# Start-up order of a hybrid SSD/NSA/retention block kernel: row statistics and small projection moved later in the weight stream, first evacuation deferred, PSUM banks redistributed

A Trainium2 kernel in Tile, reviewed for correctness before it was run.

## The reference

~~~python
import jax, jax.numpy as jnp
from jax import lax
import numpy as np
D_MODEL = 2048
BATCH = 1
SEQ = 256
DEPTH = 1
P_DIM = 256
EPS = 1e-6
NEG = -1e30
BRANCH_WIDTH = 2048
N_BRANCH = 3
A_INNER = BRANCH_WIDTH
A_HEAD_DIM = 64
A_HEADS = A_INNER // A_HEAD_DIM
A_GROUPS = 8
A_STATE = 128
A_CONV = 4
A_CONV_CH = A_INNER + 2 * A_GROUPS * A_STATE
A_CHUNK = 128
B_HEADS = 16
B_KV_HEADS = 4
B_HEAD_DIM = BRANCH_WIDTH // B_HEADS
B_KV_DIM = B_KV_HEADS * B_HEAD_DIM
CMP_LEN = 32
CMP_STRIDE = 16
CMP_HIDDEN = 256
SEL_LEN = 64
SEL_TOPK = 16
SEL_LOCAL = 2
WINDOW = 512
Q_BLOCK = 128
C_HEADS = 8
C_HEAD_DIM = BRANCH_WIDTH // C_HEADS
C_CHUNK = 128
ROPE_BASE = 10000.0
IN_SIZES = (
    A_INNER, A_INNER, A_GROUPS * A_STATE, A_GROUPS * A_STATE, A_HEADS,
    BRANCH_WIDTH, B_KV_DIM, B_KV_DIM, B_KV_DIM, B_KV_DIM, B_KV_DIM, B_KV_DIM, 3 * B_HEADS, BRANCH_WIDTH,
    BRANCH_WIDTH, BRANCH_WIDTH, BRANCH_WIDTH, BRANCH_WIDTH,
    N_BRANCH * D_MODEL,
)
IN_DIM = sum(IN_SIZES)
kernel_name = 'hybrid_ssd_nsa_retention_block'
def rms_norm(x, gain=None):
    xf = x.astype(jnp.float32)
    y = xf * lax.rsqrt(jnp.mean(xf * xf, axis=-1, keepdims=True) + EPS)
    if gain is not None:
        y = y * gain.astype(jnp.float32)
    return y.astype(x.dtype)
def masked_softmax(s, mask):
    s = jnp.where(mask, s.astype(jnp.float32), NEG)
    return jax.nn.softmax(s, axis=-1) * mask
def causal_dwconv(u, w, b):
    k, c = w.shape
    y = lax.conv_general_dilated(u, w[:, None, :].astype(u.dtype), window_strides=(1,),
                                 padding=[(k - 1, 0)], dimension_numbers=('NWC', 'WIO', 'NWC'),
                                 feature_group_count=c)
    return y + b.astype(u.dtype)
def ssd_mixer(xs, z, bm, cm, dt, conv_w, conv_b, dt_bias, a_log, d_skip, norm_w):
    b, L, _ = xs.shape
    xbc = jax.nn.silu(causal_dwconv(jnp.concatenate([xs, bm, cm], axis=-1), conv_w, conv_b))
    xs, bm, cm = jnp.split(xbc, [A_INNER, A_INNER + A_GROUPS * A_STATE], axis=-1)
    dt = jax.nn.softplus((dt + dt_bias).astype(jnp.float32))
    a = -jnp.exp(a_log.astype(jnp.float32)) * dt
    nc, r = L // A_CHUNK, A_HEADS // A_GROUPS
    xh = xs.reshape(b, nc, A_CHUNK, A_GROUPS, r, A_HEAD_DIM)
    xdt = xh * dt.reshape(b, nc, A_CHUNK, A_GROUPS, r, 1).astype(xh.dtype)
    bm = bm.reshape(b, nc, A_CHUNK, A_GROUPS, A_STATE)
    cm = cm.reshape(b, nc, A_CHUNK, A_GROUPS, A_STATE)
    a_cs = jnp.cumsum(a.reshape(b, nc, A_CHUNK, A_GROUPS, r), axis=2)
    causal = jnp.tril(jnp.ones((A_CHUNK, A_CHUNK), dtype=bool))[None, None, :, :, None, None]
    seg = a_cs[:, :, :, None] - a_cs[:, :, None, :]
    decay = jnp.exp(jnp.where(causal, seg, -jnp.inf))
    cb = jnp.einsum('bclgn,bcsgn->bclsg', cm, bm)
    y_diag = jnp.einsum('bclsg,bclsgr,bcsgrp->bclgrp', cb, decay, xdt)
    decay_end = jnp.exp(a_cs[:, :, -1:] - a_cs)
    states = jnp.einsum('bclgn,bclgr,bclgrp->bcgrpn', bm, decay_end, xdt)
    chunk_decay = jnp.exp(a_cs[:, :, -1])
    def step(hs, inp):
        s_c, d_c = inp
        return hs * d_c[..., None, None] + s_c, hs
    h0 = jnp.zeros((b, A_GROUPS, r, A_HEAD_DIM, A_STATE), jnp.float32)
    _, prev = lax.scan(step, h0, (states.astype(jnp.float32).swapaxes(0, 1), chunk_decay.swapaxes(0, 1)))
    prev = prev.swapaxes(0, 1)
    y_off = jnp.einsum('bclgn,bcgrpn,bclgr->bclgrp', cm, prev, jnp.exp(a_cs))
    y = y_diag + y_off + xh * d_skip.reshape(A_GROUPS, r, 1)
    y = y.reshape(b, L, A_INNER).astype(xs.dtype)
    return rms_norm(y * jax.nn.silu(z), norm_w)
def compress(kv, pe, w1, w2):
    b, L, hk, d = kv.shape
    n_cmp = (L - CMP_LEN) // CMP_STRIDE + 1
    idx = np.arange(n_cmp)[:, None] * CMP_STRIDE + np.arange(CMP_LEN)[None, :]
    blocks = kv[:, idx] + pe[:, None, :]
    blocks = blocks.transpose(0, 1, 3, 2, 4).reshape(b, n_cmp, hk, CMP_LEN * d)
    return jax.nn.silu(blocks @ w1) @ w2
def nsa_mixer(q, kc, vc, ks, vs, kw, vw, gates, z, cmp_pe, cmp_w1, cmp_w2):
    b, L, _ = q.shape
    r = B_HEADS // B_KV_HEADS
    scale = B_HEAD_DIM ** -0.5
    q = q.reshape(b, L, B_KV_HEADS, r, B_HEAD_DIM)
    kvs = (b, L, B_KV_HEADS, B_HEAD_DIM)
    kc, vc, ks, vs, kw, vw = [t.reshape(kvs) for t in (kc, vc, ks, vs, kw, vw)]
    kc = compress(kc, cmp_pe[0], cmp_w1[0], cmp_w2[0])
    vc = compress(vc, cmp_pe[1], cmp_w1[1], cmp_w2[1])
    n_cmp, n_sel = kc.shape[1], L // SEL_LEN
    top_k = min(SEL_TOPK, n_sel)
    cmp_end = np.arange(n_cmp) * CMP_STRIDE + CMP_LEN - 1
    ci, sj = np.arange(n_cmp)[:, None], np.arange(n_sel)[None, :]
    overlap = jnp.asarray(((ci * CMP_STRIDE < (sj + 1) * SEL_LEN) &
                           (ci * CMP_STRIDE + CMP_LEN > sj * SEL_LEN)).astype(np.float32))
    pad = jnp.zeros((b, WINDOW, B_KV_HEADS, B_HEAD_DIM), kw.dtype)
    kw_p = jnp.concatenate([pad, kw], axis=1)
    vw_p = jnp.concatenate([pad, vw], axis=1)
    gates = jax.nn.sigmoid(gates.astype(jnp.float32)).reshape(b, L, B_KV_HEADS, r, 3)
    bidx = jnp.arange(b)[:, None, None, None]
    hidx = jnp.arange(B_KV_HEADS)[None, None, :, None]
    blk = jnp.arange(n_sel)
    def block(i):
        s0 = i * Q_BLOCK
        qb = lax.dynamic_slice_in_dim(q, s0, Q_BLOCK, axis=1)
        t = s0 + jnp.arange(Q_BLOCK)
        s_c = jnp.einsum('btgrd,bngd->bgrtn', qb, kc) * scale
        p_c = masked_softmax(s_c, cmp_end[None, :] <= t[:, None])
        o_c = jnp.einsum('bgrtn,bngd->btgrd', p_c.astype(vc.dtype), vc)
        imp = jnp.einsum('bgrtn,nj->btgj', p_c, overlap)
        cur = t // SEL_LEN
        eligible = blk[None, :] * SEL_LEN <= t[:, None]
        dist = cur[:, None] - blk[None, :]
        forced = (blk[None, :] == 0) | ((dist >= 0) & (dist < SEL_LOCAL))
        imp = jnp.where(forced[None, :, None, :], jnp.inf,
                        jnp.where(eligible[None, :, None, :], imp, -jnp.inf))
        top_val, top_idx = lax.top_k(imp, top_k)
        tok = (top_idx[..., None] * SEL_LEN + jnp.arange(SEL_LEN)).reshape(b, Q_BLOCK, B_KV_HEADS, top_k * SEL_LEN)
        tok_ok = jnp.repeat(top_val > -jnp.inf, SEL_LEN, axis=-1) & (tok <= t[None, :, None, None])
        k_sel = ks[bidx, tok, hidx]
        v_sel = vs[bidx, tok, hidx]
        s_s = jnp.einsum('btgrd,btgsd->btgrs', qb, k_sel) * scale
        p_s = masked_softmax(s_s, tok_ok[:, :, :, None, :])
        o_s = jnp.einsum('btgrs,btgsd->btgrd', p_s.astype(v_sel.dtype), v_sel)
        kwb = lax.dynamic_slice_in_dim(kw_p, s0, WINDOW + Q_BLOCK, axis=1)
        vwb = lax.dynamic_slice_in_dim(vw_p, s0, WINDOW + Q_BLOCK, axis=1)
        kpos = s0 - WINDOW + jnp.arange(WINDOW + Q_BLOCK)
        m_w = (kpos[None, :] <= t[:, None]) & (kpos[None, :] > t[:, None] - WINDOW) & (kpos[None, :] >= 0)
        s_w = jnp.einsum('btgrd,bsgd->bgrts', qb, kwb) * scale
        p_w = masked_softmax(s_w, m_w)
        o_w = jnp.einsum('bgrts,bsgd->btgrd', p_w.astype(vwb.dtype), vwb)
        gb = lax.dynamic_slice_in_dim(gates, s0, Q_BLOCK, axis=1)
        o = gb[..., 0:1] * o_c + gb[..., 1:2] * o_s + gb[..., 2:3] * o_w
        return o.astype(q.dtype)
    out = lax.map(block, jnp.arange(L // Q_BLOCK))
    out = out.transpose(1, 0, 2, 3, 4, 5).reshape(b, L, BRANCH_WIDTH)
    return out * jax.nn.silu(z)
def rotary(x, pos):
    d = x.shape[-1]
    inv = ROPE_BASE ** (-jnp.arange(0, d, 2, dtype=jnp.float32) / d)
    ang = pos.astype(jnp.float32)[:, None] * inv[None, :]
    cos = jnp.cos(ang)[None, :, None, :]
    sin = jnp.sin(ang)[None, :, None, :]
    xf = x.astype(jnp.float32)
    x1, x2 = xf[..., 0::2], xf[..., 1::2]
    out = jnp.stack([x1 * cos - x2 * sin, x1 * sin + x2 * cos], axis=-1).reshape(x.shape)
    return out.astype(x.dtype)
def retention_mixer(q, k, v, z, gn_w):
    b, L, _ = q.shape
    H, d, T = C_HEADS, C_HEAD_DIM, C_CHUNK
    nc = L // T
    pos = jnp.arange(L)
    q = rotary(q.reshape(b, L, H, d), pos).reshape(b, nc, T, H, d)
    k = (rotary(k.reshape(b, L, H, d), pos) * (d ** -0.5)).reshape(b, nc, T, H, d)
    v = v.reshape(b, nc, T, H, d)
    log_g = jnp.log1p(-jnp.exp2(-5.0 - jnp.arange(H, dtype=jnp.float32)))
    i = jnp.arange(T, dtype=jnp.float32)
    diff = i[:, None] - i[None, :]
    dmat = jnp.where(diff >= 0, jnp.exp(log_g[:, None, None] * jnp.maximum(diff, 0.0)), 0.0)
    s = jnp.einsum('bcihd,bcjhd->bchij', q, k) * dmat
    inner = jnp.einsum('bchij,bcjhe->bcihe', s.astype(v.dtype), v)
    zeta = jnp.exp(log_g[:, None] * (T - 1 - i)[None, :])
    kv = jnp.einsum('bcjhd,hj,bcjhe->bchde', k, zeta, v).astype(jnp.float32)
    chunk_decay = jnp.exp(log_g * T)
    def step(R, kv_c):
        return R * chunk_decay[:, None, None] + kv_c, R
    _, r_prev = lax.scan(step, jnp.zeros((b, H, d, d), jnp.float32), kv.swapaxes(0, 1))
    r_prev = r_prev.swapaxes(0, 1)
    xi = jnp.exp(log_g[:, None] * (i + 1.0)[None, :])
    cross = jnp.einsum('bcihd,hi,bchde->bcihe', q, xi, r_prev)
    o = (inner + cross).reshape(b, L, H, d).astype(jnp.float32)
    mu = jnp.mean(o, axis=-1, keepdims=True)
    var = jnp.mean(jnp.square(o - mu), axis=-1, keepdims=True)
    o = ((o - mu) * lax.rsqrt(var + EPS)).reshape(b, L, H * d) * gn_w.astype(jnp.float32)
    return (jax.nn.silu(z.astype(jnp.float32)) * o).astype(z.dtype)
def setup_inputs(seed: int = 0) -> dict:
    key = jax.random.key(seed)
    kk = jax.random.split(key, 21)
    f32 = jnp.float32
    def nrm(k, shape, fan_in):
        return jax.random.normal(k, shape, f32) * (fan_in ** -0.5)
    def gain(k, shape):
        return 1.0 + 0.02 * jax.random.normal(k, shape, f32)
    dt0 = jnp.exp(jax.random.uniform(kk[7], (DEPTH, A_HEADS), f32, np.log(1e-3), np.log(1e-1)))
    return {
        'x': jax.random.normal(kk[0], (BATCH, SEQ, D_MODEL), f32),
        'p': jax.random.normal(kk[1], (DEPTH, BATCH, SEQ, P_DIM), f32),
        'norm_pre': gain(kk[2], (DEPTH, D_MODEL)),
        'norm_post': gain(kk[3], (DEPTH, D_MODEL)),
        'w_in': nrm(kk[4], (DEPTH, D_MODEL, IN_DIM), D_MODEL),
        'conv_w': nrm(kk[5], (DEPTH, A_CONV, A_CONV_CH), A_CONV),
        'conv_b': 0.01 * jax.random.normal(kk[6], (DEPTH, A_CONV_CH), f32),
        'dt_bias': dt0 + jnp.log(-jnp.expm1(-dt0)),
        'a_log': jnp.log(jax.random.uniform(kk[8], (DEPTH, A_HEADS), f32, 1.0, 16.0)),
        'd_skip': gain(kk[9], (DEPTH, A_HEADS)),
        'ssm_norm': gain(kk[10], (DEPTH, A_INNER)),
        'cmp_pe': 0.02 * jax.random.normal(kk[11], (DEPTH, 2, CMP_LEN, B_HEAD_DIM), f32),
        'cmp_w1': nrm(kk[12], (DEPTH, 2, CMP_LEN * B_HEAD_DIM, CMP_HIDDEN), CMP_LEN * B_HEAD_DIM),
        'cmp_w2': nrm(kk[13], (DEPTH, 2, CMP_HIDDEN, B_HEAD_DIM), CMP_HIDDEN),
        'ret_norm': gain(kk[14], (DEPTH, BRANCH_WIDTH)),
        'w_branch': nrm(kk[15], (DEPTH, N_BRANCH, BRANCH_WIDTH, D_MODEL), BRANCH_WIDTH),
        'w_out': nrm(kk[16], (DEPTH, D_MODEL, D_MODEL), D_MODEL),
        'ple_proj': nrm(kk[17], (DEPTH, P_DIM, D_MODEL), P_DIM),
        'ple_gate': nrm(kk[18], (DEPTH, D_MODEL, D_MODEL), D_MODEL),
        'ple_norm': gain(kk[19], (DEPTH, D_MODEL)),
    }
def reference(x, p, norm_pre, norm_post, w_in, conv_w, conv_b, dt_bias, a_log, d_skip,
              ssm_norm, cmp_pe, cmp_w1, cmp_w2, ret_norm, w_branch, w_out,
              ple_proj, ple_gate, ple_norm):
    b, L, _ = x.shape
    offsets = np.cumsum(IN_SIZES)[:-1].tolist()
    for i in range(DEPTH):
        h = rms_norm(x, norm_pre[i])
        (xa, za, ba, ca, dta, qb, kcb, vcb, ksb, vsb, kwb, vwb, gb, zb,
         qc, kc, vc, zc, gm) = jnp.split(h @ w_in[i], offsets, axis=-1)
        ya = ssd_mixer(xa, za, ba, ca, dta, conv_w[i], conv_b[i], dt_bias[i], a_log[i], d_skip[i], ssm_norm[i])
        yb = nsa_mixer(qb, kcb, vcb, ksb, vsb, kwb, vwb, gb, zb, cmp_pe[i], cmp_w1[i], cmp_w2[i])
        yc = retention_mixer(qc, kc, vc, zc, ret_norm[i])
        u = jnp.einsum('bsjw,jwd->bsjd', jnp.stack([ya, yb, yc], axis=2), w_branch[i])
        gates = jax.nn.sigmoid(gm.astype(jnp.float32)).reshape(b, L, N_BRANCH, D_MODEL)
        merged = jnp.sum(gates * u, axis=2).astype(x.dtype)
        x = x + rms_norm(merged @ w_out[i], norm_post[i])
        e = p[i] @ ple_proj[i]
        g = jax.nn.sigmoid((rms_norm(x) @ ple_gate[i]).astype(jnp.float32)).astype(x.dtype)
        x = x + rms_norm(g * e, ple_norm[i])
    return x
_first_inputs = setup_inputs
def setup_inputs(seed=0):
    import zlib
    import numpy as np
    out = dict(_first_inputs(seed))
    spreads = {}
    factors = {'norm_pre': 2.703,
     'norm_post': 77.464,
     'conv_b': 49.147,
     'd_skip': 200.0,
     'ssm_norm': 200.0,
     'cmp_pe': 200.0,
     'ret_norm': 158.932,
     'ple_norm': 82.917,
     'cmp_w1': 3.46,
     'cmp_w2': 3.071}
    for name, (base, spread) in spreads.items():
        noise = np.random.default_rng([zlib.crc32(name.encode()), seed]).standard_normal(out[name].shape)
        drawn = base * np.exp(spread * noise) if base else spread * noise
        out[name] = __import__('jax').numpy.asarray(drawn.astype(out[name].dtype))
    for name, factor in factors.items():
        out[name] = (out[name] * factor).astype(out[name].dtype)
    return out
_narrow_inputs = setup_inputs
def setup_inputs(seed=0):
    out = dict(_narrow_inputs(seed))
    wider = {'norm_post': 4.48, 'd_skip': 8.37, 'ssm_norm': 7.68, 'ret_norm': 5.23, 'ple_norm': 4.48}
    for name, times in wider.items():
        mean = out[name].mean()
        out[name] = (mean + times * (out[name] - mean)).astype(out[name].dtype)
    return out
_drawn_inputs = setup_inputs
def setup_inputs(seed=0):
    import zlib
    import numpy as np
    out = dict(_drawn_inputs(seed))
    spreads = {}
    factors = {}
    for name, (base, spread) in spreads.items():
        noise = np.random.default_rng([zlib.crc32(name.encode()), seed]).standard_normal(out[name].shape)
        drawn = base * np.exp(spread * noise) if base else spread * noise
        out[name] = __import__('jax').numpy.asarray(drawn.astype(out[name].dtype))
    for name, factor in factors.items():
        out[name] = (out[name] * factor).astype(out[name].dtype)
    return out
~~~

## The kernel before

This version passed the check below.

Parts that the change does not touch are left out, as marked.

~~~python
from contextlib import ExitStack
import numpy as np
import concourse.bass as bass
import concourse.tile as tile
from concourse import mybir
F32 = mybir.dt.float32
F32R = mybir.dt.float32r
AF = mybir.ActivationFunctionType
ALU = mybir.AluOpType
AX = mybir.AxisListType
P = 128
D = 2048
KT = D // P
T = 256
EPS = 1e-6
NEG = -1e30
CH = 512
OFF = dict(xa=0, za=2048, ba=4096, ca=5120, dta=6144, q=6176, kc=8224, vc=8736, ks=9248, vs=9760,
           kw=10272, vw=10784, gb=11296, zb=11344, qc=13392, kcc=15440, vcc=17488, zc=19536, gm=21584)
def plan():
    s = []
    def add(kind, n):
        s.extend(((kind, n), j) for j in range(4))
    def mix(a, b):
        for j in range(4):
            s.append((a, j))
            s.append((b, j))
    for kind, cnt in (("ba", 2), ("ca", 2), ("xa", 4), ("za", 4)):
        for n in range(cnt):
            add(kind, n)
            if kind == "ba" and n == 0:
                s.append((("sm", 0), 0))
    for n in range(4):
        add("gmA", n)
        add("wA", n)
    add("kc", 0)
    add("vc", 0)
    mix(("ks", 0), ("cmp", 0))
    mix(("vs", 0), ("cmp", 1))
    add("kw", 0)
    add("vw", 0)
    for n in range(4):
        add("q", n)
        add("zb", n)
    add("gmB", 0)
    add("qc", 0)
    for n in range(4):
        if n:
            add("gmB", n)
        add("wB", n)
    for n in range(4):
        if n:
            add("qc", n)
        add("kcc", n)
        add("vcc", n)
    for n in range(4):
        add("zc", n)
    for n in range(4):
        add("gmC", n)
    for n in range(4):
        add("wC", n)
    for n in range(4):
        add("wo", n)
    s.append((("pp", 0), 0))
    s.append((("pp", 0), 1))
    for n in range(4):
        add("pg", n)
    return s
class K:
    pass
def build(ctx, tc, I, out, LA=3, SA=2, HB=4, WARM=9):
    nc = tc.nc
    ST = plan()
    NP = len(ST)
    SM = ST.index((("sm", 0), 0))
    const = ctx.enter_context(tc.tile_pool(name="const", bufs=1))
    big = ctx.enter_context(tc.tile_pool(name="big", bufs=1))
    stream = ctx.enter_context(tc.tile_pool(name="stream", bufs=1))
    work = ctx.enter_context(tc.tile_pool(name="work", bufs=1))
    psum = ctx.enter_context(tc.tile_pool(name="psum", bufs=1, space=bass.MemoryType.PSUM))
    _n = [0]
    def nm(x):
        _n[0] += 1
        return f"{x}_{_n[0]}"
    def W(tag, shape, bufs=2, dt=F32):
        return work.tile(shape, dt, name=nm(tag), tag=tag, bufs=bufs)
    def BIG(tag, shape, dt=F32):
        return big.tile(shape, dt, name=nm(tag), tag=tag, bufs=1)
    def PS(tag, shape, bufs):
        return psum.tile(shape, F32, name=nm(tag), tag=tag, bufs=bufs)
    def mmbank():
        return PS("mm", [P, CH], 3)
    def tpbank(shape):
        return PS("tp", shape, 2)
    def bgbank(shape):
        return PS("bg", shape, 3)
    nodep = mybir.DependencyInfo(mybir.DependencyClass.NoSync, mybir.DependencyReason.DATA)
    class Chain:
        def __init__(self):
            self.last = None
        def mm(self, o, lhsT, rhs, start, stop):
            i = nc.tensor.matmul(o, lhsT, rhs, start=start, stop=stop)
            ins = getattr(i, "ins", i)
            if self.last is not None:
                tc.add_manual_dep(ins, self.last, nodep, reason="accumulation groups of a bank in order")
            self.last = ins.name
    def mm1(o, lhsT, rhs):
        nc.tensor.matmul(o, lhsT, rhs, start=True, stop=True)
    cst = const.tile([P, I["cst"].shape[1]], F32, name="cst")
    vec = const.tile([P, I["vec"].shape[1]], F32, name="vec")
    npre = const.tile([P, KT], F32, name="npre")
    nc.scalar.dma_start(npre, I["npre"])
    CP = K()
    o = 0
    for n, shp in CST:
        w = int(np.prod(shp))
        ap = cst[:, o:o + w]
        if len(shp) == 2:
            ap = ap.rearrange("p (a b) -> p a b", a=shp[0])
        setattr(CP, n, ap)
        o += w
    V = K()
    o = 0
    for n, shp in VEC:
        w = int(np.prod(shp))
        ap = vec[:, o:o + w]
        if len(shp) == 2:
            ap = ap.rearrange("p (a b) -> p a b", a=shp[0])
        elif len(shp) == 3:
            ap = ap.rearrange("p (a b c) -> p a b c", a=shp[0], b=shp[1])
        setattr(V, n, ap)
        o += w
    ident = CP.ident
    mhalf = const.tile([P, 1], F32, name="mhalf")
    nc.vector.memset(mhalf, -0.5)
    ones = const.tile([P, 1], F32, name="ones")
    nc.vector.memset(ones, 1.0)
    ld = const.tile([P, 1], F32, name="ld")
    nc.scalar.activation(ld, ones, AF.Copy)
    def rsqrt(dst, src, n):
        w = src.shape[-1]
        t = W("rs", [P, w], 2)
        nc.vector.tensor_scalar(t, src, 1.0 / n, EPS, ALU.mult, ALU.add)
        nc.gpsimd.tensor_tensor(out=dst, in0=t, in1=mhalf.to_broadcast([P, w]), op=ALU.pow)
    def tr(dst, src, k=P):
        nc.tensor.transpose(dst, src, ident[0:k, 0:k])
    raw = {}
    spl = {}
    def load(s):
        if ST[s][0][0] == "sm":
            raw[s] = stream.tile([P, KT, 80], F32, name=nm("raw"), tag="raw", bufs=3)
            nc.sync.dma_start(raw[s], I["ws"])
            return
        raw[s] = stream.tile([P, 4 * CH], F32, name=nm("raw"), tag="raw", bufs=3)
        if s < 4:
            return
        nc.sync.dma_start(raw[s], I["wst"][s if s < SM else s - 1])
    def split(s):
        if ST[s][0][0] == "sm":
            hi, lo = BIG("mg", [P, 2, KT, 80], F32R), None
            hi, lo = hi[:, 0], hi[:, 1]
            nc.scalar.activation(hi, raw[s], AF.Copy)
            nc.vector.tensor_sub(lo, raw[s], hi.bitcast(F32))
            spl[s] = (hi, lo)
            del raw[s]
            return
        hs, ls = [], []
        for h in range(2):
            hi = stream.tile([P, 2 * CH], F32R, name=nm("hi"), tag="hi", bufs=HB)
            lo = stream.tile([P, 2 * CH], F32R, name=nm("lo"), tag="lo", bufs=HB)
            hs.append(hi)
            ls.append(lo)
            if s >= 4:
                r = raw[s][:, h * 2 * CH:(h + 1) * 2 * CH]
                nc.scalar.activation(hi, r, AF.Copy)
                nc.vector.tensor_sub(lo, r, hi.bitcast(F32))
        spl[s] = (hs, ls)
        if s >= 4:
            del raw[s]
    xh = BIG("xh", [P, KT, T], F32R)
    xl = BIG("xl", [P, KT, T], F32R)
    xtr = BIG("yh", [P, KT, T])
    xn = BIG("y", [P, 2, D])
    xj = BIG("yl", [P, 2, D])
    ssx = const.tile([P, 2], F32, name="ssx")
    wz = W("u1", [P, CH], 2, mybir.dt.bfloat16)
    nc.vector.memset(wz, 0.0)
    wps = bgbank([P, CH])
    for i in range(WARM):
        nc.tensor.matmul(wps, wz[:, 0:P], wz, start=True, stop=True)
    def first(q):
        load(q)
        step = 1 if q == 0 else 2
        for k in range(0, 4, step):
            kk = slice(4 * q + k, 4 * q + k + step)
            nc.sync.dma_start(xtr[:, kk, :], I["xT"][:, kk, :])
            nc.sync.dma_start(raw[q][:, k * CH:(k + step) * CH], I["wst"][q][:, k * CH:(k + step) * CH])
    def first_split(q):
        split(q)
        hs, ls = spl[q]
        for k in range(4):
            kk = 4 * q + k
            nc.scalar.activation(xh[:, kk, :], xtr[:, kk, :], AF.Copy, scale=npre[:, kk:kk + 1])
            nc.vector.scalar_tensor_tensor(xl[:, kk, :], xtr[:, kk, :], npre[:, kk:kk + 1], xh[:, kk, :].bitcast(F32),
                                           ALU.mult, ALU.subtract)
            r = raw[q][:, k * CH:(k + 1) * CH]
            hi = hs[k // 2][:, (k % 2) * CH:(k % 2 + 1) * CH]
            nc.scalar.activation(hi, r, AF.Copy)
            nc.vector.tensor_sub(ls[k // 2][:, (k % 2) * CH:(k % 2 + 1) * CH], r, hi.bitcast(F32))
        del raw[q]
    rstd = const.tile([P, 2], F32, name="rstd")
    rsc = const.tile([P, 2], F32, name="rsc")
    qsc = const.tile([P, 2, 8], F32, name="qsc")
    ksc = const.tile([P, 2, 8], F32, name="ksc")
    strir = const.tile([P, P], F32R, name="strir")
    def stats():
        for t in range(2):
            nc.scalar.activation(xj[:, t, :], xn[:, t, :], AF.Square, accum_out=ssx[:, t:t + 1])
        rsqrt(rstd, ssx, D)
        nc.vector.tensor_scalar_mul(rsc, rstd, 128.0 ** -0.5)
        for t in range(2):
            nc.vector.tensor_scalar_mul(qsc[:, t, :], CP.xi[:, t, :], rk[t])
            nc.vector.tensor_scalar_mul(ksc[:, t, :], CP.gneg[:, t, :], rk[t])
        nc.scalar.activation(strir, CP.stri, AF.Copy)
    rk = [rstd[:, t:t + 1] for t in range(2)]
    sg = const.tile([P, 2, 48], F32, name="sg")
    dt = const.tile([P, 2, 32], F32, name="dt")
    a = const.tile([P, 2, 32], F32, name="a")
    ahl = const.tile([P, 2, 2, 32], F32R, name="ahl")
    dend = const.tile([P, 32], F32, name="dend")
    eacs = const.tile([P, 32], F32, name="eacs")
    def small(wsh, wsl):
        ps = mmbank()
        for k in range(KT):
            for i, (x_, w_) in enumerate(((xh, wsh), (xh, wsl), (xl, wsh))):
                nc.tensor.matmul(ps[0:80, 0:T], w_[:, k, :], x_[:, k, :], start=(k == 0 and i == 0),
                                 stop=(k == KT - 1 and i == 2))
        sT = W("u1", [80, T], 2)
        nc.scalar.activation(sT, ps[0:80, 0:T], AF.Copy)
        pst = tpbank([P, 2, 80])
        for t in range(2):
            tr(pst[:, t, :], sT[:, t * P:(t + 1) * P], 80)
# ... lines 243 to 274 left out
    S = K()
    S.ev = {}
    def evac_raw(ps, scale):
        r = W("ev", [P, CH], 4)
        nc.scalar.activation(r, ps, AF.Copy, scale=scale)
        return r
# ... lines 281 to 300 left out
    def bg_ba(n):
        if n == 0:
            S.BC = BIG("yl", [P, 16, T])
            S.misc = BIG("mg", [P, 2, D])
            S.y = BIG("y", [P, 2, D])
        conv([S.ev["ba", n, t] for t in range(2)], 16 + 4 * n, lambda pr: S.BC[:, 4 * n + 2 * pr:4 * n + 2 * pr + 2, :])
        tp = tpbank([P, 4, P])
        for g in range(4):
# ... lines 309 to 311 left out
    def bg_ca(n):
        conv([S.ev["ca", n, t] for t in range(2)], 24 + 4 * n,
             lambda pr: S.BC[:, 8 + 4 * n + 2 * pr:8 + 4 * n + 2 * pr + 2, :])
        S.CB = S.misc[:, 0, :].rearrange("p (c g l) -> p c g l", c=2, g=8)
# ... lines 316 to 322 left out
    def bg_xa(n):
        xs = [W("u2", [P, 2, T], 2) for _ in range(2)]
        conv([S.ev["xa", n, t] for t in range(2)], 4 * n, lambda pr: xs[pr])
        hsl = slice(8 * n, 8 * n + 8)
        ysl = slice(n * CH, (n + 1) * CH)
# ... lines 328 to 330 left out
        for c in range(2):
# ... lines 332 to 337 left out
            nc.vector.tensor_tensor(out=S.y[:, c, ysl].rearrange("p (h d) -> p h d", h=8), in0=tph,
                                    in1=bc(V.dsk[:, hsl]), op=ALU.mult)
            xdt.append(xd)
        xe = W("u3", [P, 8, 64], 4)
        nc.gpsimd.tensor_tensor(out=xe, in0=xdt[0], in1=bc(dend[:, hsl]), op=ALU.mult)
# ... lines 343 to 348 left out
        for c in range(2):
            yd = bgbank([P, CH])
            for gi in range(2):
# ... lines 352 to 359 left out
                M = W("u5", [P, 4, P], 2)
# ... lines 361 to 374 left out
    def ev_z(ps, n, t):
        sz = W("ev", [P, CH], 4)
        nc.scalar.activation(sz, ps, AF.Silu, scale=rk[t])
        ysl = S.y[:, t, n * CH:(n + 1) * CH]
        nc.vector.tensor_tensor(out=ysl, in0=ysl, in1=sz, op=ALU.mult)
    def put_T(tp, hi, lo, ct, gain):
        if gain is None:
            nc.scalar.activation(hi[:, ct:ct + 2, :], tp, AF.Copy)
            nc.vector.tensor_tensor(out=lo[:, ct:ct + 2, :], in0=tp, in1=hi[:, ct:ct + 2, :].bitcast(F32),
                                    op=ALU.subtract)
        else:
            for jj in range(2):
                c = ct + jj
# ... lines 388 to 390 left out
    def bg_z(n, gain):
        if n == 0:
            S.yh = BIG("yh", [P, KT, T], F32R)
            S.yl = BIG("yl", [P, KT, T], F32R)
        for pr in range(2):
            tp = to_T([S.y[:, t, n * CH:(n + 1) * CH] for t in range(2)], pr)
            put_T(tp, S.yh, S.yl, 4 * n + 2 * pr, gain)
    def bg_zb(n):
        for pr in range(2):
            tp = to_T([S.ev["zb", n, t] for t in range(2)], pr)
            sl = slice(4 * n + 2 * pr, 4 * n + 2 * pr + 2)
            nc.vector.tensor_tensor(out=S.y[:, sl, :], in0=S.y[:, sl, :], in1=tp, op=ALU.mult)
        if n < 3:
            return
        S.yh = BIG("yh", [P, KT, T], F32R)
        S.yl = BIG("yl", [P, KT, T], F32R)
        for c in range(0, KT, 2):
            nc.scalar.activation(S.yh[:, c:c + 2, :], S.y[:, c:c + 2, :], AF.Copy)
            nc.vector.tensor_tensor(out=S.yl[:, c:c + 2, :], in0=S.y[:, c:c + 2, :],
                                    in1=S.yh[:, c:c + 2, :].bitcast(F32), op=ALU.subtract)
    def bg_za(n):
        if n == 0:
            S.ssA = W("ssA", [P, 2, 4], 1)
        for t in range(2):
            jk = W("u6", [P, CH], 2)
            nc.scalar.activation(jk, S.y[:, t, n * CH:(n + 1) * CH], AF.Square, accum_out=S.ssA[:, t, n:n + 1])
        bg_z(n, V.ssm)
        if n == 3:
            s2 = W("s2", [P, 2], 1)
            nc.vector.tensor_reduce(s2, S.ssA, AX.X, ALU.add)
            S.rA = const.tile([P, 2], F32, name="rA")
            rsqrt(S.rA, s2, D)
    def bg_k(kind):
        rows = [S.ev[kind, 0, t] for t in range(2)]
        if kind == "ks":
            S.k2 = BIG("yh", [P, 2, 4, 2, 272], F32R)
        for pr in range(2):
            tp = to_T(rows, pr)
            if kind in ("kc", "vc"):
                if pr == 0:
                    S.kcT = W("gate", [P, 4, T], 1)
                nc.scalar.activation(S.kcT[:, 2 * pr:2 * pr + 2, :], tp, AF.Copy)
            else:
                sl = slice(2 * pr, 2 * pr + 2)
                c0 = 0 if kind == "ks" else P
                hi, lo = (S.k2[:, i, sl, :, c0:c0 + P] for i in range(2))
                tpv = tp.rearrange("p g (c n) -> p g c n", c=2)
                nc.scalar.activation(hi, tpv, AF.Copy)
                nc.vector.tensor_tensor(out=lo, in0=tpv, in1=hi.bitcast(F32), op=ALU.subtract)
    def bg_cmpin(i):
        bg_k("kc" if i == 0 else "vc")
        if i == 0:
            S.blk = [None, None]
            S.w2 = W("u2", [P, 2, 2, P], 2)
            nc.sync.dma_start(S.w2, I["w2"])
            S.sid = W("u2", [P, P], 2)
            nc.sync.dma_start(S.sid, I["sid"])
            S.blkbuf = BIG("yl", [P, 32, 120], F32R)
        bl = S.blkbuf if i == 0 else BIG("y", [P, 32, 120], F32R)
        for l0 in range(0, 32, 8):
            bf = W("u1", [P, 8, 4, 15], 2)
# ... lines 452 to 461 left out
    def bg_cmpout(i, ps):
# ... lines 463 to 471 left out
        if i == 0:
            for kt in range(2):
                ch.mm(op[:, 0, :], S.w2[:, 0, kt, :], hid[:, kt, :], kt == 0, kt == 1)
            src = op[:, 0, :].rearrange("p (g n) -> p g n", g=4)[:, :, 0:16]
            hi, lo = (S.k2[:, i, :, 0, 256:272] for i in range(2))
# ... lines 477 to 489 left out
    def bg_q(g):
# ... lines 491 to 563 left out
        def mix(t, prs, pcT):
# ... lines 565 to 567 left out
            for b in range(2):
                for kt in range(t + 1):
# ... lines 570 to 576 left out
                    for i, (a_, b_) in enumerate(((0, ph), (0, pl), (1, ph))):
                        och.mm(ob, S.v2[:, a_, b, kt, g * P:(g + 1) * P], b_, b == 0 and kt == 0 and i == 0, False)
            och.mm(ob, S.vc2[:, g, :], pcT, False, True)
            nc.scalar.activation(S.y[:, 4 * g:4 * g + 4, tsl], ob, AF.Copy)
        pr0, ss0 = soft(0)
# ... lines 582 to 584 left out
    def ev_rot(ps, kind, n, t):
        tab = qsc if kind == "qc" else ksc
        rot = W("u3", [P, 2, 2, P], 4)
        t1 = W("u1", [P, 2, 2, P], 2)
# ... lines 589 to 598 left out
    def bg_vcc(n):
        if n == 0:
            S.y = BIG("y", [P, 2, D])
        for h in range(2):
            hd = 2 * n + h
            tt = []
            for kind in ("qc", "kcc"):
                rows = [S.ev[kind, n, t].rearrange("p h e d -> p (h e d)") for t in range(2)]
                tp = to_T(rows, h)
                x_ = W("u4" if kind == "qc" else "u5", [P, 2, T], 2)
                nc.scalar.activation(x_, tp, AF.Copy)
                tt.append(x_)
            qT, kT = tt
            sp = bgbank([P, 3, P])
            ch = Chain()
            for c in range(2):
                for d in range(2):
                    ch.mm(sp[:, 0:2, :] if c == 0 else sp[:, 2, :], kT[:, d, c * P:(c + 1) * P], qT[:, d, c * P:], d == 0,
                          d == 1)
            Sm = W("u6", [P, 3, P], 2)
# ... lines 619 to 623 left out
            nc.vector.tensor_tensor(out=S2[:, 1], in0=Sm, in1=S2[:, 0].bitcast(F32), op=ALU.subtract)
            v = [[x_[:, h * 256:(h + 1) * 256] for x_ in S.ev["vcc", n, t]] for t in range(2)]
            ob = bgbank([P, 2, 256])
            ch = Chain()
            for c, j, t in ((0, 0, 0), (1, 1, 0), (1, 2, 1)):
                for i, (a_, b_) in enumerate(((0, 0), (0, 1), (1, 0))):
                    ch.mm(ob[:, c, :], S2[:, a_, j, :], v[t][b_], i == 0 and t == 0, i == 2 and t == c)
            st6 = W("st6", [P, 2, 6], 2)
            mv = W("mv", [P, 2, 2], 2)
# ... lines 633 to 640 left out
    def ev_w(ps, br, n, t):
        sl = slice(n * CH, (n + 1) * CH)
        g = S.gate[n][t]
        if br == "A":
            if n == 0 and t == 0:
                S.mg = BIG("mg", [P, 2, D])
            nc.vector.scalar_tensor_tensor(S.mg[:, t, sl], ps, S.rA[:, t:t + 1], g, ALU.mult, ALU.mult)
        else:
            tmp = W("u6", [P, CH], 2)
            nc.vector.tensor_tensor(out=tmp, in0=ps, in1=g, op=ALU.mult)
            nc.gpsimd.tensor_tensor(out=S.mg[:, t, sl], in0=S.mg[:, t, sl], in1=tmp, op=ALU.add)
    def ev_gm(ps, br, n, t):
        if t == 0:
            if n == 0:
                S.gate = {}
            if br == "C":
                if n == 0:
                    S.gC = BIG("y", [P, 2, D])
                S.gate[n] = [S.gC[:, i, n * CH:(n + 1) * CH] for i in range(2)]
            else:
                g = W("gate", [P, 2, CH], 1) if (br, n) != ("B", 0) else None
                S.gate[n] = [g[:, i, :] if g is not None else W("ev", [P, CH], 4) for i in range(2)]
        nc.scalar.activation(S.gate[n][t], ps, AF.Sigmoid, scale=rk[t])
    def bg_wC(n):
        if n == 0:
            S.mh = BIG("xh", [P, KT, T], F32R)
            S.ml = BIG("xl", [P, KT, T], F32R)
        for pr in range(2):
            tp = to_T([S.mg[:, t, n * CH:(n + 1) * CH] for t in range(2)], pr)
            put_T(tp, S.mh, S.ml, 4 * n + 2 * pr, None)
    def ev_wo(ps, n, t):
        if n == 0 and t == 0:
            S.x1 = BIG("mg", [P, 2, D])
            S.xr = BIG("y", [P, 2, D])
            for tt in range(2):
                nc.sync.dma_start(S.xr[:, tt, :], I["xn"][tt])
            S.gn = []
            for m in range(4):
                S.gn.append(W("u3", [P, CH], 4))
                nc.sync.dma_start(S.gn[m], I["npost"][:, m * CH:(m + 1) * CH])
            S.pT = W("u1", [P, 2, T], 2)
            nc.sync.dma_start(S.pT, I["pT"])
            S.ph = W("u4", [P, 2, T], 2, F32R)
            S.pl = W("u4", [P, 2, T], 2, F32R)
# ... lines 685 to 694 left out
        jk = W("u6", [P, CH], 2)
        nc.scalar.activation(jk, ps, AF.Square, accum_out=S.ss1[:, t, n:n + 1])
        nc.vector.tensor_tensor(out=S.x1[:, t, sl], in0=ps, in1=S.gn[n], op=ALU.mult)
        if n == 3:
            if t == 0:
                S.x1h = BIG("yh", [P, KT, T], F32R)
                S.x1l = BIG("yl", [P, KT, T], F32R)
            fin_x1(t)
    def tot(ss, t, dst):
# ... lines 704 to 706 left out
    def fin_x1(t):
# ... lines 708 to 719 left out
        for n in range(4):
            sl = slice(n * CH, (n + 1) * CH)
            jk = W("u6", [P, CH], 2)
            nc.scalar.activation(jk, S.x1[:, t, sl], AF.Square, accum_out=S.ss2[:, t, n:n + 1])
        tot(S.ss2, t, S.r2)
    def mm_pp(j, hs, ls):
        if j == 0:
            S.e = BIG("xh", [P, 2, D])
            S.ge = S.e
        S.pn = BIG("xl", [P, D])
        nc.sync.dma_start(S.pn, I["plen"])
        for nn in range(2):
            n = 2 * j + nn
            for t in range(2):
                ps = mmbank()
                tsl = slice(t * P, (t + 1) * P)
                for k in range(2):
                    wh = hs[nn][:, k * CH:(k + 1) * CH]
                    wl = ls[nn][:, k * CH:(k + 1) * CH]
                    for i, (x_, w_) in enumerate(((S.ph, wh), (S.ph, wl), (S.pl, wh))):
                        nc.tensor.matmul(ps, x_[:, k, tsl], w_, start=(k == 0 and i == 0), stop=(k == 1 and i == 2))
                nc.scalar.activation(S.e[:, t, n * CH:(n + 1) * CH], ps, AF.Copy)
    def ev_pg(ps, n, t, half=None):
        c0, w = (n * CH, CH) if half is None else (n * CH + half * 256, 256)
        sl = slice(c0, c0 + w)
        g = W("ev", [P, w], 4)
        nc.scalar.activation(g, ps, AF.Sigmoid, scale=S.r2[:, t:t + 1])
        nc.vector.tensor_tensor(out=g, in0=g, in1=S.e[:, t, sl], op=ALU.mult)
        jk = W("u6", [P, w], 2)
        col = n if half is None else n + half
        nc.scalar.activation(jk, g, AF.Square, accum_out=S.ss3[:, t, col:col + 1])
        nc.vector.tensor_tensor(out=S.ge[:, t, sl], in0=g, in1=S.pn[:, sl], op=ALU.mult)
        if n < 3 or half == 0:
            return
        tot(S.ss3, t, S.r3)
# ... lines 755 to 758 left out
        for c0, c1 in ((0, 704), (704, 1408)):
            nc.vector.scalar_tensor_tensor(S.ge[:, t, c0:c1], S.ge[:, t, c0:c1], S.r3[:, t:t + 1], S.x1[:, t, c0:c1],
                                           ALU.mult, ALU.add)
            nc.sync.dma_start(ot[:, c0:c1], S.ge[:, t, c0:c1])
        nc.scalar.dma_start(ot[:, 1408:2048], S.ge[:, t, 1408:2048])
    def evac(ch, ps, t):
        kind, n = ch
        if kind in ("ba", "ca", "xa", "kc", "vc", "ks", "kw"):
            S.ev[kind, n, t] = evac_raw(ps, rk[t])
        elif kind == "vcc":
            hi, lo = (W("ev", [P, CH], 4, F32R) for _ in range(2))
            nc.scalar.activation(hi, ps, AF.Copy, scale=rk[t])
            nc.vector.scalar_tensor_tensor(lo, ps, rk[t], hi.bitcast(F32), ALU.mult, ALU.subtract)
            S.ev[kind, n, t] = hi, lo
        elif kind == "q":
            S.ev[kind, n, t] = evac_raw(ps, rsc[:, t:t + 1])
        elif kind in ("vs", "vw"):
            if kind == "vs" and t == 0:
                S.v2 = BIG("yl", [P, 2, 2, 2, CH], F32R)
            b = 0 if kind == "vs" else 1
            hi = S.v2[:, 0, b, t, :]
            nc.scalar.activation(hi, ps, AF.Copy, scale=rk[t])
            nc.vector.scalar_tensor_tensor(S.v2[:, 1, b, t, :], ps, rk[t], hi.bitcast(F32), ALU.mult, ALU.subtract)
        elif kind in ("qc", "kcc"):
            S.ev[kind, n, t] = ev_rot(ps, kind, n, t)
        elif kind == "zb":
            S.ev[kind, n, t] = W("ev", [P, CH], 4)
            nc.scalar.activation(S.ev[kind, n, t], ps, AF.Silu, scale=rk[t])
        elif kind in ("za", "zc"):
            ev_z(ps, n, t)
        elif kind[:2] == "gm":
            ev_gm(ps, kind[2], n, t)
        elif kind in ("wA", "wB", "wC"):
            ev_w(ps, kind[1], n, t)
        elif kind == "wo":
            ev_wo(ps, n, t)
        elif kind == "pg":
            ev_pg(ps, n, t)
    def after(ch):
        kind, n = ch
        f = {"ba": lambda: bg_ba(n), "ca": lambda: bg_ca(n), "xa": lambda: bg_xa(n), "za": lambda: bg_za(n),
             "kc": lambda: bg_cmpin(0), "vc": lambda: bg_cmpin(1), "ks": lambda: bg_k("ks"), "kw": lambda: bg_k("kw"),
             "q": lambda: bg_q(n), "zb": lambda: bg_zb(n), "vcc": lambda: bg_vcc(n),
             "zc": lambda: bg_z(n, V.ret), "wC": lambda: bg_wC(n)}.get(kind)
        if f:
            f()
    def lhs(kind):
        if kind in ("wA", "wB", "wC"):
            return S.yh, S.yl
        if kind == "wo":
            return S.mh, S.ml
        if kind == "pg":
            return S.x1h, S.x1l
        return xh, xl
    acc = {}
    def mm_part(ch, j, t, hs, ls, half=None):
        H, L = lhs(ch[0])
        key = (ch, t, half)
        if j == 0:
            acc[key] = mmbank() if half is None else bgbank([P, 256])
        ps = acc[key]
        tsl = slice(t * P, (t + 1) * P)
        c0, c1 = (0, CH) if half is None else (half * 256, half * 256 + 256)
        for k in range(4):
            wh, wl = (w[k // 2][:, (k % 2) * CH + c0:(k % 2) * CH + c1] for w in (hs, ls))
            kk = 4 * j + k
            nc.tensor.matmul(ps, H[:, kk, tsl], wh, start=(kk == 0), stop=False)
            nc.tensor.matmul(ps, H[:, kk, tsl], wl, start=False, stop=False)
            nc.tensor.matmul(ps, L[:, kk, tsl], wh, start=False, stop=(kk == KT - 1))
        if j == 3:
            if half is None:
                evac(ch, ps, t)
            else:
                ev_pg(ps, ch[1], t, half)
            del acc[key]
    cacc = {}
    def mm_cmp(i, j, hs, ls):
        if j == 0:
            cacc[i] = bgbank([P, CH])
        ps = cacc[i]
        for l8 in range(8):
            l = 8 * j + l8
            for q, w_ in enumerate((hs, ls)):
                nc.tensor.matmul(ps[0:120, 0:256], S.blk[i][:, l, :], w_[l8 // 4][:, (l8 % 4) * 256:(l8 % 4 + 1) * 256],
                                 start=(l == 0 and q == 0), stop=(l == 31 and q == 1))
        if j == 3:
            bg_cmpout(i, ps)
    for q in range(4):
        first(q)
    for t in range(2):
        nc.sync.dma_start(xn[:, t, :], I["xn"][t])
    nc.sync.dma_start(cst, I["cst"])
    nc.sync.dma_start(vec, I["vec"])
    done = [4, 4]
    pend = []
    def ahead(s):
        while done[0] <= min(s + LA, NP - 1):
            load(done[0])
            done[0] += 1
            while done[1] <= min(s + SA, done[0] - 1):
                split(done[1])
                done[1] += 1
        while done[1] <= min(s + SA, NP - 1):
            split(done[1])
            done[1] += 1
    def flush():
        while pend:
            after(pend.pop(0))
    s = 0
    while s < NP:
        ch, j = ST[s]
        two = (ch == ("wo", 3) and j == 2) or (ch == ("pg", 0) and j == 0) or (ch == ("pg", 3) and j == 2)
        if s < 4:
            first_split(s)
            if s == 3:
                stats()
        ahead(s)
        if ch[0] == "cmp":
            flush()
            mm_cmp(ch[1], j, *spl[s])
        elif ch[0] == "sm":
            flush()
            small(*spl[s])
        elif ch[0] == "pp":
            mm_pp(j, *spl[s])
        elif two:
            ahead(s + 1)
            with tc.manual_schedule(engines={nc.tensor.engine}) if ch == ("pg", 3) else ExitStack():
                for t, half in ((0, None), (1, 0), (1, 1)) if ch == ("pg", 3) else ((0, None), (1, None)):
                    mm_part(ch, j, t, *spl[s], half)
                    flush()
                    mm_part(ch, j + 1, t, *spl[s + 1], half)
            del spl[s]
            s += 1
            j += 1
        else:
            for t, half in ((0, None), (1, 0), (1, 1)) if ch == ("pg", 3) else ((0, None), (1, None)):
                mm_part(ch, j, t, *spl[s], half)
                flush()
        del spl[s]
        if j == 3:
            pend.append(ch)
        s += 1
CST = [("ident", (P,)), ("tri", (P,)), ("stri", (P,)), ("cos", (2, P)), ("sin", (2, P)),
       ("causal", (P,)), ("cadd", (2, 16)), ("cmul", (2, 16)), ("xi", (2, 8)), ("gneg", (2, 8))]
VEC = [("ssm", (16,)), ("ret", (16,)), ("cw", (32, 4)), ("cb", (32,)), ("dtb", (32,)), ("alog", (32,)),
       ("dsk", (32,)), ("pe", (2, 32))]
_lg = np.log1p(-np.exp2(-5.0 - np.arange(8)))
def constants():
    i = np.arange(P)
    c = {}
    c["ident"] = np.eye(P)
    c["tri"] = i[:, None] <= i[None, :]
    c["stri"] = i[:, None] > i[None, :]
    inv = np.float32(10000.0) ** (-np.arange(0, 256, 2, dtype=np.float32) / np.float32(256))
    pos = np.arange(T, dtype=np.float32)
    ang = (pos[:, None] * inv[None, :]).astype(np.float32)
    c["cos"] = np.cos(ang).reshape(2, P, P).transpose(1, 0, 2)
    c["sin"] = np.sin(ang).reshape(2, P, P).transpose(1, 0, 2)
    tt = np.arange(T).reshape(2, P).T
    c["causal"] = np.where(i[None, :] <= i[:, None], 0.0, NEG)
    n = np.arange(16)
    ok = (n * 16 + 31)[None, None, :] <= tt[:, :, None]
    c["cadd"] = np.where(ok, 0.0, NEG)
    c["cmul"] = ok
    c["xi"] = np.exp(_lg * (tt[:, :, None] + 1.0))
    c["gneg"] = np.exp(-_lg * (tt[:, :, None] + 1.0)) / 16.0
    return np.ascontiguousarray(
        np.concatenate([np.asarray(c[k], np.float64).reshape(P, -1) for k, _ in CST], 1).astype(np.float32))
# ... lines 928 to 933 left out
def layout(inputs):
    f = {k: np.asarray(v) for k, v in inputs.items()}
    w_in = f["w_in"][0]
    def cols(x):
        return x.reshape(-1, P).T
    def rep(x):
        return np.broadcast_to(x[None, :], (P, x.shape[0]))
    def block(w):
        return w.reshape(4, 4, P, CH).transpose(0, 2, 1, 3).reshape(4, P, 4 * CH)
    def chunk(kind, n):
        sl = slice(n * CH, (n + 1) * CH)
        if kind[:2] == "gm":
            o = OFF["gm"] + D * "ABC".index(kind[2]) + n * CH
            return w_in[:, o:o + CH]
        if kind in ("wA", "wB", "wC"):
            return f["w_branch"][0, "ABC".index(kind[1])][:, sl]
        if kind == "wo":
            return f["w_out"][0][:, sl]
        if kind == "pg":
            return f["ple_gate"][0][:, sl]
        o = OFF[kind] + n * CH
        w = w_in[:, o:o + CH]
        if kind in ("qc", "kcc"):
            w = w.reshape(D, 2, P, 2).transpose(0, 1, 3, 2).reshape(D, CH)
        return w
    ST = plan()
    ST.remove((("sm", 0), 0))
    wst = np.empty((len(ST), P, 4 * CH), np.float32)
    cache = {}
    for s, (ch, j) in enumerate(ST):
        if ch[0] == "cmp":
            w = f["cmp_w1"][0, ch[1]].reshape(4, 8, P, 256)[j]
            wst[s] = w.transpose(1, 0, 2).reshape(P, 2048)
        elif ch[0] == "pp":
            w = f["ple_proj"][0][:, j * 1024:(j + 1) * 1024].reshape(2, P, 2, CH)
            wst[s] = w.transpose(1, 2, 0, 3).reshape(P, 2048)
        else:
            if ch not in cache:
                cache[ch] = block(chunk(*ch))
            wst[s] = cache[ch][j]
    ws = np.concatenate([w_in[:, OFF["dta"]:OFF["dta"] + 32], w_in[:, OFF["gb"]:OFF["gb"] + 48]], 1)
    v = {"ssm": cols(f["ssm_norm"][0]), "ret": cols(f["ret_norm"][0]),
         "cw": f["conv_w"][0].reshape(4, 32, P).transpose(2, 1, 0), "cb": cols(f["conv_b"][0]),
         "dtb": rep(f["dt_bias"][0]), "alog": rep(f["a_log"][0]), "dsk": rep(f["d_skip"][0]),
         "pe": f["cmp_pe"][0].transpose(2, 0, 1)}
    x = f["x"][0]
    return {
        "wst": wst,
        "ws": np.ascontiguousarray(ws.reshape(KT, P, 80).transpose(1, 0, 2)),
        "xT": np.ascontiguousarray(x.T.reshape(KT, P, T).transpose(1, 0, 2)),
        "xn": np.ascontiguousarray(x.reshape(2, P, D)),
        "pT": np.ascontiguousarray(f["p"][0, 0].T.reshape(2, P, T).transpose(1, 0, 2)),
        "npost": np.ascontiguousarray(rep(f["norm_post"][0])),
# ... lines 987 to 989 left out
        "npre": np.ascontiguousarray(cols(f["norm_pre"][0])),
        "vec": np.ascontiguousarray(np.concatenate([v[k].reshape(P, -1) for k, _ in VEC], 1)),
        "cst": constants(),
    }
def kernel(**inputs):
# ... lines 995 to 998 left out
    I = {n: nc.dram_tensor(n, a.shape, mybir.dt.from_np(a.dtype), kind="ExternalInput").ap() for n, a in arrays.items()}
    out = nc.dram_tensor("out_0_dram", (T, D), F32, kind="ExternalOutput").ap()
    with tile.TileContext(nc, schedule_with_timeline_sim=True) as tc:
        with ExitStack() as ctx:
            build(ctx, tc, I, out)
    r = run_bass_kernel_spmd(nc, [arrays], core_ids=[0])
    return r.results[0]["out_0_dram"].reshape(1, T, D)
~~~

## The change

The change takes the load of the untransposed `x` and its sum of squares off the critical start-up path. The two `xn` halves become entries in the stream plan, staged through the `raw` buffers inside chunk ba1, and the constants are loaded after stream entry 5. Chunk ba0 keeps its two accumulators in PSUM until the row scale is known and is evacuated then, so TensorE can begin without waiting for the norm. The small dt/gate projection moves behind ba1, and one PSUM bank moves from the background tag to the matmul tag to hold the delayed accumulators.

~~~diff
--- before.py
+++ after.py
@@ -19,17 +19,20 @@
            kw=10272, vw=10784, gb=11296, zb=11344, qc=13392, kcc=15440, vcc=17488, zc=19536, gm=21584)
 def plan():
     s = []
     def add(kind, n):
-        s.extend(((kind, n), j) for j in range(4))
+        for j in range(4):
+            s.append(((kind, n), j))
+            if (kind, n) == ("ba", 1) and j in (1, 2):
+                s.append((("xn", j - 1), 0))
     def mix(a, b):
         for j in range(4):
             s.append((a, j))
             s.append((b, j))
     for kind, cnt in (("ba", 2), ("ca", 2), ("xa", 4), ("za", 4)):
         for n in range(cnt):
             add(kind, n)
-            if kind == "ba" and n == 0:
+            if kind == "ba" and n == 1:
                 s.append((("sm", 0), 0))
     for n in range(4):
         add("gmA", n)
         add("wA", n)
@@ -71,9 +74,9 @@
 def build(ctx, tc, I, out, LA=3, SA=2, HB=4, WARM=9):
     nc = tc.nc
     ST = plan()
     NP = len(ST)
-    SM = ST.index((("sm", 0), 0))
+    WI = [sum(c[0] not in ("sm", "xn") for c, _ in ST[:i]) for i in range(NP)]
     const = ctx.enter_context(tc.tile_pool(name="const", bufs=1))
     big = ctx.enter_context(tc.tile_pool(name="big", bufs=1))
     stream = ctx.enter_context(tc.tile_pool(name="stream", bufs=1))
     work = ctx.enter_context(tc.tile_pool(name="work", bufs=1))
@@ -88,13 +91,13 @@
         return big.tile(shape, dt, name=nm(tag), tag=tag, bufs=1)
     def PS(tag, shape, bufs):
         return psum.tile(shape, F32, name=nm(tag), tag=tag, bufs=bufs)
     def mmbank():
-        return PS("mm", [P, CH], 3)
+        return PS("mm", [P, CH], 4)
     def tpbank(shape):
         return PS("tp", shape, 2)
     def bgbank(shape):
-        return PS("bg", shape, 3)
+        return PS("bg", shape, 2)
     nodep = mybir.DependencyInfo(mybir.DependencyClass.NoSync, mybir.DependencyReason.DATA)
     class Chain:
         def __init__(self):
             self.last = None
@@ -145,18 +148,30 @@
     def tr(dst, src, k=P):
         nc.tensor.transpose(dst, src, ident[0:k, 0:k])
     raw = {}
     spl = {}
+    dma = [None]
     def load(s):
         if ST[s][0][0] == "sm":
             raw[s] = stream.tile([P, KT, 80], F32, name=nm("raw"), tag="raw", bufs=3)
             nc.sync.dma_start(raw[s], I["ws"])
             return
         raw[s] = stream.tile([P, 4 * CH], F32, name=nm("raw"), tag="raw", bufs=3)
         if s < 4:
             return
-        nc.sync.dma_start(raw[s], I["wst"][s if s < SM else s - 1])
+        dma[0] = nc.sync.dma_start(raw[s], I["xn"][ST[s][0][1]] if ST[s][0][0] == "xn" else I["wst"][WI[s]])
     def split(s):
+        if ST[s][0][0] == "xn":
+            t = ST[s][0][1]
+            nc.scalar.activation(xj, raw[s], AF.Square, accum_out=ssx[:, t:t + 1])
+            spl[s] = None
+            del raw[s]
+            if t == 1:
+                stats()
+                for ev in late:
+                    evac(*ev)
+                pend.append(("ba", 0))
+            return
         if ST[s][0][0] == "sm":
             hi, lo = BIG("mg", [P, 2, KT, 80], F32R), None
             hi, lo = hi[:, 0], hi[:, 1]
             nc.scalar.activation(hi, raw[s], AF.Copy)
@@ -179,10 +194,9 @@
             del raw[s]
     xh = BIG("xh", [P, KT, T], F32R)
     xl = BIG("xl", [P, KT, T], F32R)
     xtr = BIG("yh", [P, KT, T])
-    xn = BIG("y", [P, 2, D])
-    xj = BIG("yl", [P, 2, D])
+    xj = BIG("yl", [P, D])
     ssx = const.tile([P, 2], F32, name="ssx")
     wz = W("u1", [P, CH], 2, mybir.dt.bfloat16)
     nc.vector.memset(wz, 0.0)
     wps = bgbank([P, CH])
@@ -213,10 +227,8 @@
     qsc = const.tile([P, 2, 8], F32, name="qsc")
     ksc = const.tile([P, 2, 8], F32, name="ksc")
     strir = const.tile([P, P], F32R, name="strir")
     def stats():
-        for t in range(2):
-            nc.scalar.activation(xj[:, t, :], xn[:, t, :], AF.Square, accum_out=ssx[:, t:t + 1])
         rsqrt(rstd, ssx, D)
         nc.vector.tensor_scalar_mul(rsc, rstd, 128.0 ** -0.5)
         for t in range(2):
             nc.vector.tensor_scalar_mul(qsc[:, t, :], CP.xi[:, t, :], rk[t])
@@ -810,8 +822,9 @@
         if kind == "pg":
             return S.x1h, S.x1l
         return xh, xl
     acc = {}
+    late = []
     def mm_part(ch, j, t, hs, ls, half=None):
         H, L = lhs(ch[0])
         key = (ch, t, half)
         if j == 0:
@@ -825,9 +838,11 @@
             nc.tensor.matmul(ps, H[:, kk, tsl], wh, start=(kk == 0), stop=False)
             nc.tensor.matmul(ps, H[:, kk, tsl], wl, start=False, stop=False)
             nc.tensor.matmul(ps, L[:, kk, tsl], wh, start=False, stop=(kk == KT - 1))
         if j == 3:
-            if half is None:
+            if ch == ("ba", 0):
+                late.append((ch, ps, t))
+            elif half is None:
                 evac(ch, ps, t)
             else:
                 ev_pg(ps, ch[1], t, half)
             del acc[key]
@@ -844,17 +859,17 @@
         if j == 3:
             bg_cmpout(i, ps)
     for q in range(4):
         first(q)
-    for t in range(2):
-        nc.sync.dma_start(xn[:, t, :], I["xn"][t])
-    nc.sync.dma_start(cst, I["cst"])
-    nc.sync.dma_start(vec, I["vec"])
     done = [4, 4]
     pend = []
     def ahead(s):
         while done[0] <= min(s + LA, NP - 1):
             load(done[0])
+            if done[0] == 5:
+                with tc.issue_after(getattr(dma[0], "ins", dma[0])):
+                    nc.sync.dma_start(cst, I["cst"])
+                    nc.sync.dma_start(vec, I["vec"])
             done[0] += 1
             while done[1] <= min(s + SA, done[0] - 1):
                 split(done[1])
                 done[1] += 1
@@ -869,12 +884,12 @@
         ch, j = ST[s]
         two = (ch == ("wo", 3) and j == 2) or (ch == ("pg", 0) and j == 0) or (ch == ("pg", 3) and j == 2)
         if s < 4:
             first_split(s)
-            if s == 3:
-                stats()
         ahead(s)
-        if ch[0] == "cmp":
+        if ch[0] == "xn":
+            pass
+        elif ch[0] == "cmp":
             flush()
             mm_cmp(ch[1], j, *spl[s])
         elif ch[0] == "sm":
             flush()
@@ -895,9 +910,9 @@
             for t, half in ((0, None), (1, 0), (1, 1)) if ch == ("pg", 3) else ((0, None), (1, None)):
                 mm_part(ch, j, t, *spl[s], half)
                 flush()
         del spl[s]
-        if j == 3:
+        if j == 3 and ch != ("ba", 0):
             pend.append(ch)
         s += 1
 CST = [("ident", (P,)), ("tri", (P,)), ("stri", (P,)), ("cos", (2, P)), ("sin", (2, P)),
        ("causal", (P,)), ("cadd", (2, 16)), ("cmul", (2, 16)), ("xi", (2, 8)), ("gneg", (2, 8))]
@@ -956,9 +971,9 @@
         if kind in ("qc", "kcc"):
             w = w.reshape(D, 2, P, 2).transpose(0, 1, 3, 2).reshape(D, CH)
         return w
     ST = plan()
-    ST.remove((("sm", 0), 0))
+    ST = [c for c in ST if c[0][0] not in ("sm", "xn")]
     wst = np.empty((len(ST), P, 4 * CH), np.float32)
     cache = {}
     for s, (ch, j) in enumerate(ST):
         if ch[0] == "cmp":
~~~

## The check

The check is the build for the chip, then a run in the instruction-level simulator with its race detector on. The run must end, and the outputs must be finite and agree with the reference within bounds. The ways it can end:

A. it passes
B. a data race: two accesses to the same memory (SBUF, PSUM or DRAM) that nothing orders, a PSUM bank conflict among them
C. a semaphore race: a wait that different increments can meet, or an increment or clear that is not ordered with a wait and can change what the wait sees
D. deadlock or hang: instructions wait on each other for ever, whether the build finds the cycle, the simulator stops, or the run times out
E. NaN or inf turns up in an output or on the way
F. wrong values: finite, but they differ from the reference by more than the check allows
G. a read of memory that was never written or still holds another tile's data, or an access out of bounds
H. the build refuses the kernel: no space, an operand or instruction that the hardware rules do not allow, or a check of the builder such as low-precision accumulation
I. the chip stops the program with an error

## The review, before the run

**New plan.** ba0 occupies s=0..3. Then come ba1 j0=4, ba1 j1=5, xn0=6, ba1 j2=7, xn1=8, ba1 j3=9, sm=10 and ca0=11..14. `ahead(s)` loads up to s+3 and splits up to s+2. So split(4) runs at s=2, split(6) at s=4, split(8) at s=6, split(9) at s=7 and split(10) at s=8.

**Checked and found safe**
- Weight indices: `WI[s]` skips `sm` and `xn`, and `layout` filters the same two kinds. Entries 0..3 still use `I["wst"][q]`.
- Shapes: `raw` is [P, 2048], `I["xn"][t]` is [128, 2048] and `xj` is [P, D].
- Statistics: `ssx` columns 0 and 1 are both written before `stats()`, which split(8) calls. The late `evac` calls follow it and read `rk[t]`.
- Matmul banks: ba0 t0/t1 and ba1 t0/t1 are open together, which is four, and the tag has 4. The ba0 evacuations need only `rstd`, so they can drain before `small` asks for a bank.
- PSUM total: 4 + 2 + 2 = 8 banks. The Trainium skill ("PSUM — Partial Sum Buffer") gives 8 per partition.
- `bg` with 2 banks: the split pg3 halves need two. `cacc[0]` and `cacc[1]` do not overlap. The hidden part of `bg_q` is a smaller doubt.
- Tag `yl`: `xj` is written at split(6) and split(8), before `S.BC`, and has no later use. Tag `y` has lost `xn`, which only helps.
- `cst`/`vec`: their DMAs are queued behind load(5), which needs only `raw[2]` freed by `first_split(2)`. No constant is needed before that point, so there is no cycle there.

**Least trusted: tag `mg`, one slot.** Two early tiles share it. One is the small projection's split weights, `BIG("mg", [P, 2, KT, 80], F32R)` in `split`. The other is `S.misc = BIG("mg", [P, 2, D])` in `bg_ba(0)`.

Before the change, sm was entry 4, so its split was traced at s=2. `bg_ba(0)` was flushed at s=4. The weights took the slot first, `small` consumed them, and `S.misc` then followed.

After the change:
1. At s=6, split(8) runs `pend.append(("ba", 0))`. The `xn` branch does `pass`, so nothing is flushed.
2. At s=7 (ba1 j2), `ahead(7)` splits entry 9 only. After the t=0 matmuls, `flush()` traces `bg_ba(0)`. It transposes B into `tp` and copies it out. The copy is in omitted lines, but `S.misc` is allocated there, and its second half is the only visible home for that data.
3. At s=8, `ahead(8)` reaches split(10). Only then does it write the sm `hi`/`lo` in `mg`.

First writes of a tag follow code order, so `S.misc` gets the only slot and the sm weights wait for its release. That release needs every accessor of `S.misc`. `bg_ca` places `S.CB` in it, and `bg_xa` reads CB and the transposed B for the decay and state matmuls.

`bg_xa` depends on `dt`, `a`, `dend` and `eacs`; for example, `xe` is built with `bc(dend[:, hsl])`. Those are produced by the small projection from `small(*spl[s])`, whose operands are the sm tile.

The cycle is: sm weights → release of `S.misc` → `bg_xa` → `dend`/`dt` → `small` → sm weights. Reordering ready work cannot break it. The sm raw tile also stays pinned in one of the three `raw` slots. The builder should report a slot deadlock before any simulation.

The remaining doubt is whether the omitted lines of `bg_ba` write `S.misc`. If its first write were in `bg_ca`, traced after s=14, the sm tile would come first and this cycle would vanish.

**Numerics.** The arithmetic is unchanged; only its order moves.

Chances: A 9%, B 1%, C 1%, D 84%, E 0.5%, F 1%, G 1.5%, H 1.5%, I 0.5%.

Forecast: D

## The result

The version deadlocked.

~~~text
DeadlockException: Deadlock detected!
Tile mg_66_488 (needed by I-489, InstActivation from kernel.py::177) is waiting for a slot of tag 'mg' of pool 'big' (bufs=1); all of that tag's slots are held by mg_58_436.
Tile raw_101_702 (needed by I-703, InstDMACopy from kernel.py::161) is waiting for a slot of tag 'raw' of pool 'stream' (bufs=3); all of that tag's slots are held by raw_52_413, raw_74_529, raw_94_666.
Tile hi_95_668 (needed by I-670, InstActivation from kernel.py::190) is waiting for a slot of tag 'hi' of pool 'stream' (bufs=4); all of that tag's slots are held by hi_68_493, hi_70_497, hi_75_531, hi_77_535.
If the tiles on a line above must be live at the same time, raise bufs= for their tag or give some of them another tag.
  line 1016, in kernel: with tile.TileContext(nc, schedule_with_timeline_sim=True) as tc:
~~~

## The repair

A later version passed the same check. Against the failing version:

~~~diff
--- before.py
+++ after.py
@@ -166,19 +166,19 @@
             spl[s] = None
             del raw[s]
             if t == 1:
                 stats()
                 for ev in late:
                     evac(*ev)
                 pend.append(("ba", 0))
             return
         if ST[s][0][0] == "sm":
-            hi, lo = BIG("mg", [P, 2, KT, 80], F32R), None
+            hi, lo = BIG("yh", [P, 2, KT, 80], F32R), None
             hi, lo = hi[:, 0], hi[:, 1]
             nc.scalar.activation(hi, raw[s], AF.Copy)
             nc.vector.tensor_sub(lo, raw[s], hi.bitcast(F32))
             spl[s] = (hi, lo)
             del raw[s]
             return
         hs, ls = [], []
         for h in range(2):
             hi = stream.tile([P, 2 * CH], F32R, name=nm("hi"), tag="hi", bufs=HB)
~~~

## Why

**The fault.** Two early tiles share the one slot of tag `mg`, and the change reversed the order in which the code first writes them. They are the small projection's split weights, `BIG("mg", [P, 2, KT, 80], F32R)`, and `S.misc = BIG("mg", [P, 2, D])` in `bg_ba(0)`.

**Order before the change.** `sm` was plan entry 4, so `ahead(2)` split it. `bg_ba(0)` was flushed at s=4. The weights had the slot first, and `S.misc` only had to wait for the matmuls of `small`, which need nothing from `S.misc`.

**Order after the change.** `sm` is entry 10.
- At s=6, `split(8)` runs `pend.append(("ba", 0))`.
- At s=7, `ahead(7)` loads entry 10 and splits entry 9. The first `flush()` then runs `bg_ba(0)`.
- At s=8, `ahead(8)` loads entry 11 and splits entry 10. This is the first write of the weights.

The names in the message bear this out. Counting `nm` calls from `raw_52` as the load of entry 10, `split(9)` takes 53 to 56, `S.BC` takes 57 and `S.misc` takes 58. The holder is `mg_58_436`. The load of entry 11 takes 65 and the weights take 66. The waiter is `mg_66_488`, at an InstActivation, which fits `nc.scalar.activation(hi, raw[s], AF.Copy)`. A tile gets its slot at its first write, so an omitted line of `bg_ba(0)` does write `S.misc`.

**The cycle.** In code order the holder `S.misc` comes first and the waiter second. `S.misc` is released only after its last accessor. `S.CB` is a view of it, made in `bg_ca`, which is traced after the small projection. `bg_xa`, later still, scales by `bc(dend[:, hsl])`, and `dend` belongs to the small projection. `small` cannot run without the weights, and the weights wait for `S.misc`.

**The other two lines are consequences.** `raw_52` is the small projection's raw tile, pinned because its split cannot write. Counting on, `hi_68` and `hi_70` are the split of entry 11, and `hi_75` and `hi_77` that of entry 12. Both entries belong to ca0. `hi_95` is the split of entry 13. Entry 13's raw tile is `raw_74`, so it stays held, and `raw_94` (entry 14) stays behind it. Then `raw_101` finds no slot.

Why the ca0 matmuls do not free entries 11 and 12 is not printed. A likely reason is that tiles of tag `mm` are first written in code order, and the bank of `small` comes before those of ca0.

**The repair.** It has one changed line, which moves the weights to `BIG("yh", [P, 2, KT, 80], F32R)`. The earlier tile of `yh` is `xtr`, last read by `first_split` at s=3. The next is `S.yh` in `bg_z`, traced with za, well after `small`. The weights therefore wait only for readers that are already able to finish, and `small` frees them before `S.yh` needs the slot. They need 2·16·80·4 = 10,240 bytes per partition against 16,384 for `xtr`, so the slot does not grow. This removes the cyclic edge and does not merely silence the check. The tags `raw` and `hi` are untouched, which confirms that they only followed.

**Not settled.** The writers of `dend`, and every accessor of `S.misc`, are in omitted lines, so the link from `S.misc` through `bg_xa` to `dend` is inferred. Moving `sm` back ahead of the flush, or giving `mg` a second slot, is not run.

## On a chip

Nothing reaches the chip: the exception is raised where the `TileContext` closes, before `run_bass_kernel_spmd` is called. This rests on the tool message and the code, and no run shows what a hand-synchronised form of the same order would do.

## The review in hindsight

The forecast D was right, and the cause was the one reported. The deciding step was placing both first writes of `mg` in code order: `flush()` at s=7 traces `bg_ba(0)`, and only "At s=8, `ahead(8)` reaches split(10)". The review then followed the release of `S.misc` forward to `bg_xa` and back through `dend` to `small`.

Its stated doubt, whether omitted lines of `bg_ba` write `S.misc`, was fair, and the message answers it: the holder's number matches `S.misc` and it already held the slot.

One thing stayed short. The review noted that the sm raw tile would stay pinned, but it did not follow the stall on to tags `hi` and `raw`, which make up two of the three lines of the message. That did not affect the letter.

## What to carry to other kernels

When a change moves a step later in a prefetched stream, list every tile of each single-slot tag that the step writes, in the order of first write, before and after the move. Prefetch distance and deferred work both shift that order, so count the trip at which each first write is traced. If two tiles of a `bufs=1` tag swap places, check whether any later accessor of the new holder depends on the new waiter; if so, it is a deadlock. In a message with several waiting tiles, look for the line whose holder needs the waiter's result, because the others may only be queues behind it.
